# A change to a kernel

A Trainium2 kernel in Tile. Each change is traced through the code before it is run; then its result is given, and at the end why.

## The inputs

From the reference program:

~~~python
D_MODEL = 1024
BATCH = 1
SEQ = 256
DEPTH = 2
HEAD_DIM = 64
A_HEADS = 4
A_CONFIGS = ((128, 1), (512, 4), (2048, 16))
B_HEADS = 4
B_KV_HEADS = 2
B_WINDOW = 128
ROPE_THETA = 150000.0
C_HEADS = 8
C_KV_HEADS = 2
CMP_BLOCK = 32
CMP_STRIDE = 16
CMP_HIDDEN = 256
SEL_BLOCK = 64
SEL_TOPK = 16
C_WINDOW = 512
BLOCK = 128
REL_BUCKETS = 32
REL_MAX_DIST = 2048
D_FF = 4 * D_MODEL
MIX_WIDTH = (A_HEADS + B_HEADS + C_HEADS) * HEAD_DIM
DN_ALPHA = (2 * DEPTH) ** 0.25
DN_BETA = (8 * DEPTH) ** -0.25
LN_EPS = 1e-5
NEG = -1e30
FORCE = 1e4
IN_WIDTHS = (
    A_HEADS * HEAD_DIM, A_HEADS * HEAD_DIM, A_HEADS * HEAD_DIM,
    B_HEADS * HEAD_DIM, B_KV_HEADS * HEAD_DIM, B_KV_HEADS * HEAD_DIM,
    C_HEADS * HEAD_DIM,
    C_KV_HEADS * HEAD_DIM, C_KV_HEADS * HEAD_DIM,
    C_KV_HEADS * HEAD_DIM, C_KV_HEADS * HEAD_DIM,
    C_KV_HEADS * HEAD_DIM, C_KV_HEADS * HEAD_DIM,
    C_HEADS * 3,
)
N_IN = sum(IN_WIDTHS)
_drawn_inputs = setup_inputs
def setup_inputs(seed: int = 0) -> dict:
    key = jax.random.key(seed)
    ks = jax.random.split(key, 16)
    f32 = jnp.float32
    nrm = lambda k, shape, s: jax.random.normal(k, shape, f32) * s
    return {
        "x": nrm(ks[0], (BATCH, SEQ, D_MODEL), 1.0),
        "c": nrm(ks[1], (BATCH, D_MODEL), 1.0),
        "positions": jnp.broadcast_to(jnp.arange(SEQ, dtype=jnp.int32), (BATCH, SEQ)),
        "w_in": nrm(ks[2], (DEPTH, D_MODEL, N_IN), D_MODEL ** -0.5),
        "w_out": nrm(ks[3], (DEPTH, MIX_WIDTH, D_MODEL), DN_BETA * MIX_WIDTH ** -0.5),
        "rel_bias": nrm(ks[4], (REL_BUCKETS, A_HEADS + C_HEADS), 0.2),
        "sinks": nrm(ks[5], (DEPTH, B_HEADS), 1.0),
        "cmp_pos": nrm(ks[6], (DEPTH, 2, CMP_BLOCK, HEAD_DIM), 0.1),
        "cmp_w1": nrm(ks[7], (DEPTH, 2, CMP_BLOCK * HEAD_DIM, CMP_HIDDEN), (CMP_BLOCK * HEAD_DIM) ** -0.5),
        "cmp_w2": nrm(ks[8], (DEPTH, 2, CMP_HIDDEN, HEAD_DIM), CMP_HIDDEN ** -0.5),
        "mlp_w1": nrm(ks[9], (DEPTH, D_MODEL, D_FF), D_MODEL ** -0.5),
        "mlp_w2": nrm(ks[10], (DEPTH, D_FF, D_MODEL), DN_BETA * D_FF ** -0.5),
        "ada_w": nrm(ks[11], (DEPTH, D_MODEL, 6 * D_MODEL), 0.1 * D_MODEL ** -0.5),
        "ada_b": nrm(ks[12], (DEPTH, 6 * D_MODEL), 0.01),
        "ln_g": 1.0 + nrm(ks[13], (DEPTH, 2, D_MODEL), 0.02),
        "ln_b": nrm(ks[14], (DEPTH, 2, D_MODEL), 0.02),
    }
def setup_inputs(seed=0):
    import zlib
    import numpy as np
    out = dict(_drawn_inputs(seed))
    spreads = {}
    factors = {'rel_bias': 4.184, 'sinks': 8.0, 'cmp_pos': 5.082, 'ada_b': 4.644}
    for name, (base, spread) in spreads.items():
        noise = np.random.default_rng([zlib.crc32(name.encode()), seed]).standard_normal(out[name].shape)
        drawn = base * np.exp(spread * noise) if base else spread * noise
        out[name] = __import__('jax').numpy.asarray(drawn.astype(out[name].dtype))
    for name, factor in factors.items():
        out[name] = (out[name] * factor).astype(out[name].dtype)
    return out
~~~

## The kernel

This version passes the check below.

~~~python
import math
from contextlib import ExitStack
import numpy as np
import concourse.bass as bass
import concourse.tile as tile
from concourse import mybir
from concourse._compat import with_exitstack
F32 = mybir.dt.float32
F32R = mybir.dt.float32r
I32 = mybir.dt.int32
AF = mybir.ActivationFunctionType
OP = mybir.AluOpType
AX = mybir.AxisListType
PSUM = bass.MemoryType.PSUM
DRAM = bass.MemoryType.DRAM
S, D, DEPTH, FF, N_IN = 256, 1024, 2, 4096, 2584
KC = D // 128
NCMP = 15
BIG = 1e30
LN_EPS = 1e-5
RT2 = math.sqrt(2.0)
GELU_C = math.sqrt(2.0 / math.pi)
NTOE = 384
_c = lambda o, n=64: list(range(o, o + n))
T_TILES = (
    [_c(1792, 128), _c(1920, 128), _c(2048, 128), _c(2304, 128)]
    + [_c(1280 + 64 * g) + _c(1280 + 64 * (g + 4)) for g in range(4)]
    + [_c(768 + 64 * t) + _c(768 + 64 * (t + 2)) for t in range(2)]
    + [_c(1024, 128), _c(0, 128), _c(128, 128), _c(256, 128), _c(384, 128)]
)
VC_COLS = _c(2176, 128) + _c(2432, 128) + _c(2560, 24)
VAB_COLS = _c(512, 256) + _c(1152, 128)
NVC, NVAB = len(VC_COLS), len(VAB_COLS)
_FIRST = [c for t in T_TILES[:10] for c in t] + VC_COLS
NFIRST = len(_FIRST)
_LATE = [("t10", 0, 8, T_TILES[10]), ("vab0", 0, 4, VAB_COLS), ("vab1", 4, 4, VAB_COLS),
         ("t11", 0, 8, T_TILES[11] + T_TILES[12]), ("t13", 0, 8, T_TILES[13] + T_TILES[14])]
CHUNKS = [[(f"k{k}", k, 1, _FIRST) for k in range(KC)] + _LATE,
          [("vc0", 0, 4, VC_COLS), ("vc1", 4, 4, VC_COLS)]
          + [(f"t{t}", 0, 8, T_TILES[t] + T_TILES[t + 1]) for t in (0, 2, 4, 6, 8)] + _LATE]
CHUNK_OFF = [{}, {}]
for _l in range(DEPTH):
    _o = 0
    for _n, _k0, _nk, _cols in CHUNKS[_l]:
        CHUNK_OFF[_l][_n] = (_o, _nk, len(_cols))
        _o += 128 * _nk * len(_cols)
W_IN_SIZE = _o
MIX_ROWS = ([r for g in range(4) for r in _c(512 + 64 * g) + _c(512 + 64 * (g + 4))]
            + [r for t in range(2) for r in _c(256 + 64 * t) + _c(256 + 64 * (t + 2))]
            + _c(0, 256))
ADA = {1: (1024, 1536, 0, 512), 2: (4096, 4608, 3072, 3584)}
GATE = {3: 2048, 4: 5120}
def _consts():
    i = np.arange(128)
    ident = np.eye(128, dtype=np.float32)
    swap64 = np.zeros((128, 128), np.float32)
    swap64[(i + 64) % 128, i] = 1.0
    swap32 = np.zeros((128, 128), np.float32)
    swap32[i ^ 32, i] = 1.0
    dist = 128 + i[:, None] - np.arange(256)[None, :]
    maskb = np.where((dist >= 0) & (dist <= 127), 0.0, BIG).astype(np.float32)
    q = np.arange(256).reshape(2, 128).T
    valid = (16 * np.arange(16)[None, None, :] + 31 <= q[:, :, None]) & (np.arange(16) < NCMP)
    cmask = np.where(valid, 0.0, BIG).astype(np.float32).reshape(128, 32)
    cval = valid.astype(np.float32).reshape(128, 32)
    half = 32
    freq = (np.float32(150000.0) ** (-np.arange(half, dtype=np.float32) / half)).astype(np.float32)
    frq = freq[i % 32][:, None]
    sgn = np.where(i % 64 < 32, -1.0, 1.0).astype(np.float32)[:, None]
    mhalf = np.full((128, 1), -0.5, np.float32)
    sel = (i[:, None] % 32 == np.arange(32)[None, :]).astype(np.float32)
    vmask = (i[:, None] // 16 == np.arange(8)[None, :]).astype(np.float32)
    return np.concatenate([ident, swap64, swap32, maskb, cmask, cval, frq, sgn, mhalf, sel, vmask], axis=1)
def _onehot():
    d = (NTOE - 1 - 127) - np.arange(NTOE) + 0
    d = 255 - np.arange(NTOE)
    dd = np.maximum(d, 1).astype(np.float32)
    large = 16 + (np.log(dd / 16) / math.log(2048 / 16) * 16).astype(np.int32)
    b = np.where(d < 16, np.maximum(d, 0), np.minimum(large, 31))
    out = np.zeros((33, 2, NTOE), np.float32)
    ok = d >= 0
    for g in range(2):
        out[b[ok], g, np.nonzero(ok)[0]] = -1.0
        out[32, g, ~ok] = BIG
    cnt = ((d <= 128).astype(np.float32) + (d % 4 == 0) + (d % 16 == 0)).astype(np.float32)
    a = np.where(cnt > 0, -np.log(np.maximum(cnt, 1)), BIG)
    out[32, 0] = np.where(ok, a, BIG)
    return out
CO = dict(ident=0, swap64=128, swap32=256, maskb=384, cmask=640, cval=672, frq=704, sgn=705, mhalf=706, sel=707, vmask=739)
NCO = 747
P1 = dict(c=0, ab0=8, sel2=24)
NP1 = 26
P2 = dict(ab=0, ln=48, pos=96, w2=160, sink=672)
NP2 = 680
@with_exitstack
def trunk_kernel(ctx: ExitStack, tc: tile.TileContext, a):
    nc = tc.nc
    pool = lambda name, bufs=1, **k: ctx.enter_context(tc.tile_pool(name=name, bufs=bufs, **k))
    cst = pool("cst")
    big = pool("big")
    raw = pool("raw", 4)
    spl = pool("spl", 4)
    att = pool("att")
    wk = pool("wk", 3)
    sm = pool("sm", 3)
    ps = pool("ps", 2, space=PSUM)
    dr = pool("dr", space=DRAM)
    p1 = cst.tile([128, NP1], F32, name="p1")
    nc.sync.dma_start(p1, a["p1"])
    def rawload(src, n=2048):
        t = raw.tile([128, 2048], F32, name="raw", tag="raw")
        nc.sync.dma_start(t[:, :n], src)
        return t
    def flat(src, off, n):
        return bass.AP(tensor=src.tensor, offset=src.offset + off, ap=[[n, 128], [1, n]])
    co = cst.tile([128, NCO], F32, name="co")
    ident = co[:, 0:128]
    sw64, sw32 = co[:, 128:256], co[:, 256:384]
    cc = lambda k, n: co[:, CO[k]:CO[k] + n]
    p2 = cst.tile([128, NP2], F32, name="p2")
    pp = lambda k, o, n: p2[:, P2[k] + o:P2[k] + o + n]
    se = cst.tile([128, 3, KC], F32, name="se")
    cT = p1[:, 0:KC]
    nc.scalar.activation(se[:, 0], cT, AF.Exp, scale=-1.0)
    nc.vector.tensor_scalar(se[:, 0], se[:, 0], 1.0, None, op0=OP.add)
    nc.vector.reciprocal(se[:, 1], se[:, 0])
    nc.vector.tensor_tensor(se[:, 2], cT, se[:, 1], op=OP.mult)
    silu = se[:, 2]
    crep = cst.tile([128, KC, 32], F32, name="crep")
    nc.vector.tensor_copy(crep, se[:, 2][:, :, None].to_broadcast([128, KC, 32]))
    hT = big.tile([128, 2, KC, S], F32R, name="hT")
    ones = cst.tile([128, 32], F32, name="ones")
    nc.vector.memset(ones, 1.0)
    ROUND = {}
    def gemv_mm(gv, t, kc, j, cols, width, start, stop):
        nc.tensor.matmul(gv[32 * j:32 * j + 32, :width], crep[:, kc, :], t[:, cols:cols + width],
                         start=start, stop=stop, tile_position=(0, 32 * j), skip_group_check=True)
    def parts(t, n):
        hi = spl.tile([128, 1024], F32R, name="whi")[:, :n]
        lo = spl.tile([128, 1024], F32R, name="wlo")[:, :n]
        nc.scalar.activation(hi, t, AF.Copy)
        nc.vector.tensor_tensor(lo, t, hi.bitcast(F32), op=OP.subtract)
        return hi, lo
    def split(t, rows, n):
        out = []
        for i in range(0, rows, 1024 // n):
            step = min(1024 // n, rows - i)
            hi, lo = parts(t[:, i * n:(i + step) * n], step * n)
            out += [(hi[:, k * n:(k + 1) * n], lo[:, k * n:(k + 1) * n]) for k in range(step)]
        return out
    def gemv(l, r, dve=False):
        gate = r in GATE
        w = 256 if gate else 512
        nk = 2 if gate else 1
        if dve:
            acc = [att.tile([128, D], F32, name="qk", tag="qk", bufs=3) for _ in range(1 if gate else 2)]
        else:
            gv = ps.tile([128, 512], F32, name="gv", tag="gv", bufs=1)
        for st in range(KC // nk):
            t = rawload(a["adag"][l, r - 3, st] if gate else a["ada"][l, r - 1, st])
            for k in range(nk):
                kc = st * nk + k
                if dve:
                    for i, ac in enumerate(acc):
                        src = t[:, (k + i) * D:(k + i + 1) * D]
                        if kc == 0:
                            nc.vector.tensor_scalar(ac, src, silu[:, kc:kc + 1], None, op0=OP.mult)
                        else:
                            nc.vector.scalar_tensor_tensor(ac, src, silu[:, kc:kc + 1], ac, op0=OP.mult, op1=OP.add)
                    continue
                for j in range(4):
                    gemv_mm(gv, t, kc, j, (k * 4 + j) * w, w, kc == 0, kc == KC - 1)
            yield
        if dve:
            gv = ps.tile([128, 512], F32, name="gv", tag="gv", bufs=1)
            for j in range(4):
                nc.tensor.matmul(gv[32 * j:32 * j + 32, :w], ones,
                                 acc[j * w // D][:, j * w % D:j * w % D + w], start=True, stop=True,
                                 tile_position=(0, 32 * j), skip_group_check=True)
        rs = wk.tile([128, 512], F32, name="rs", tag="tmp")
        nc.scalar.activation(rs[:, :w], gv[:, :w], AF.Copy)
        if gate:
            abg = wk.tile([128, 512], F32, name="abg", tag="tmp")[:, :256]
            g0 = a["abg"]
            nc.sync.dma_start(abg, bass.AP(tensor=g0.tensor, offset=g0.offset + (l * 2 + r - 3) * D,
                                           ap=[[256, 4], [0, 32], [1, 256]]))
            nc.vector.scalar_tensor_tensor(rs[:, :256], rs[:, :256], 1.0, abg, op0=OP.add, op1=OP.add)
            gd = dr.tile([4, 256], F32, name=f"gd{l}{r}")
            nc.sync.dma_start(gd, rs[0:128:32, :256])
            G = big.tile([128, D], F32, name=f"G{r}")
            nc.sync.dma_start(G, bass.AP(tensor=gd.tensor, offset=gd.offset, ap=[[0, 128], [1, D]]))
            ROUND[l, r] = G
            return
        tp = ps.tile([128, 4, 128], F32, name="tp", tag="pt", bufs=1)
        for i in range(4):
            nc.tensor.transpose(tp[:, i, :], rs[:, i * 128:(i + 1) * 128], ident)
        md = sm.tile([128, 4, 4], F32, name="md")
        ab = {(0, 2): 0, (1, 1): 1, (1, 2): 2}[l, r]
        nc.vector.tensor_tensor(md, tp[:, :, 0:128:32],
                                pp("ab", 16 * ab, 16).rearrange("p (i j) -> p i j", i=4), op=OP.add)
        sb = sm.tile([128, 2, 4, 2], F32, name="sb", bufs=3)
        gam = pp("ln", 16 * ab, 8).rearrange("p (i j) -> p i j", i=4)
        bet = pp("ln", 16 * ab + 8, 8).rearrange("p (i j) -> p i j", i=4)
        nc.vector.scalar_tensor_tensor(sb[:, 0], md[:, :, 0:2], 1.0, gam, op0=OP.add, op1=OP.mult)
        nc.vector.scalar_tensor_tensor(sb[:, 1], md[:, :, 0:2], 1.0, bet, op0=OP.add, op1=OP.mult)
        nc.vector.tensor_tensor(sb[:, 1], sb[:, 1], md[:, :, 2:4], op=OP.add)
        ROUND[l, r] = sb
    fill = []
    def filler(k):
        for _ in range(k):
            while fill:
                try:
                    next(fill[0])
                    break
                except StopIteration:
                    fill.pop(0)
    def first_h(kc):
        gv = ps.tile([128, 512], F32, name="gv", tag="gv", bufs=1)
        t = rawload(a["ada0"][kc])
        for k in range(KC):
            for s in range(2):
                j = 2 * (k % 2) + s
                gemv_mm(gv, t, k, j, (k * 2 + s) * 128, 128, k < 2, k >= KC - 2)
        rs = wk.tile([128, 512], F32, name="rs", tag="tmp")
        nc.scalar.activation(rs[:, :128], gv[:, :128], AF.Copy)
        nc.tensor.matmul(gv[:, 256:258], rs[:, :128], p1[:, 24:26], start=True, stop=True)
        md = sm.tile([128, 2], F32, name="md0")
        nc.vector.scalar_tensor_tensor(md[:, 0:1], gv[:, 256:257], 1.0, p1[:, 8 + 2 * kc:9 + 2 * kc],
                                       op0=OP.add, op1=OP.add)
        nc.vector.tensor_tensor(md[:, 1:2], gv[:, 257:258], p1[:, 9 + 2 * kc:10 + 2 * kc], op=OP.add)
        if kc % 2 == 0:
            nc.sync.dma_start(xT[:, kc:kc + 2], a["xT"][:, kc:kc + 2])
        h32 = wk.tile([128, 512], F32, name="h32", tag="tmp")[:, :S]
        nc.vector.tensor_scalar(h32, xT[:, kc], md[:, 0:1], md[:, 1:2], op0=OP.mult, op1=OP.add)
        nc.scalar.activation(hT[:, 0, kc], h32, AF.Copy)
        nc.vector.tensor_tensor(hT[:, 1, kc], h32, hT[:, 0, kc].bitcast(F32), op=OP.subtract)
    def first_chunk(kc, prs, vs):
        off, _, n = CHUNK_OFF[0][f"k{kc}"]
        t = rawload(flat(a["w_in"][0], off, n), n)
        ws = [parts(t[:, :768], 768), parts(t[:, 768:n], n - 768)]
        for pr, o in enumerate(prs):
            hi, lo = ws[pr // 3]
            for i in range(2):
                c = slice((2 * pr % 6 + i) * 128, (2 * pr % 6 + i + 1) * 128)
                nc.tensor.matmul(o[:, i], hi[:, c], hT[:, 0, kc], start=kc == 0 and i == 0, stop=False,
                                 skip_group_check=True)
                nc.tensor.matmul(o[:, i], hi[:, c], hT[:, 1, kc], start=False, stop=False, skip_group_check=True)
                nc.tensor.matmul(o[:, i], lo[:, c], hT[:, 0, kc], start=False, stop=kc == KC - 1,
                                 skip_group_check=True)
        hi, lo = (w[:, 512:] for w in ws[1])
        for b, o in enumerate(vs):
            v_mm(o, b, kc, hi, lo)
    def wchunk(l, name):
        off, nk, n = CHUNK_OFF[l][name]
        t = rawload(flat(a["w_in"][l], off, nk * n), nk * n)
        return split(t, nk, n)
    def t_pair(w, n=2):
        o = ps.tile([128, n, S], F32, name="mm", tag="mm")
        for i in range(n):
            c = slice(i * 128, (i + 1) * 128)
            for kc in range(KC):
                hi, lo = w[kc]
                nc.tensor.matmul(o[:, i], hi[:, c], hT[:, 0, kc], start=kc == 0, stop=False, skip_group_check=True)
                nc.tensor.matmul(o[:, i], hi[:, c], hT[:, 1, kc], start=False, stop=False, skip_group_check=True)
                nc.tensor.matmul(o[:, i], lo[:, c], hT[:, 0, kc], start=False, stop=kc == KC - 1,
                                 skip_group_check=True)
        return o
    def v_mm(o, b, kc, hi, lo):
        t = slice(b * 128, (b + 1) * 128)
        nc.tensor.matmul(o, hT[:, 0, kc, t], hi, start=kc == 0, stop=False)
        nc.tensor.matmul(o, hT[:, 0, kc, t], lo, start=False, stop=False)
        nc.tensor.matmul(o, hT[:, 1, kc, t], hi, start=False, stop=kc == KC - 1)
    def v_tile(ws, b, n):
        o = ps.tile([128, n], F32, name="mmv", tag="mm")
        for kc in range(KC):
            v_mm(o, b, kc, *ws[kc])
        return o
    def normalise(b, halves, G, lnb, last):
        r = wk.tile([128, D], F32, name="r", bufs=2)
        st = sm.tile([128, 2, 6], F32, name="st")
        for h in range(2):
            s = slice(h * 512, (h + 1) * 512)
            tmp = wk.tile([128, 512], F32, name="tmp", tag="tmp")
            nc.vector.tensor_tensor(tmp, halves[h], G[:, s], op=OP.mult)
            nc.vector.scalar_tensor_tensor(r[:, s], x[:, b, s], RT2, tmp, op0=OP.mult, op1=OP.add)
            nc.vector.bn_stats(st[:, h], r[:, s])
        mv = sm.tile([128, 2], F32, name="mv")
        nc.vector.bn_aggr(mv, st)
        ve = sm.tile([128, 2], F32, name="ve")
        nc.vector.tensor_scalar(ve[:, 0:1], mv[:, 1:2], LN_EPS, None, op0=OP.add)
        nc.gpsimd.tensor_tensor(ve[:, 1:2], ve[:, 0:1], cc("mhalf", 1), op=OP.pow)
        nc.vector.tensor_scalar(r[:, :512], r[:, :512], mv[:, 0:1], ve[:, 1:2], op0=OP.subtract, op1=OP.mult)
        nc.vector.scalar_tensor_tensor(ve[:, 0:1], mv[:, 0:1], -1.0, ve[:, 1:2], op0=OP.mult, op1=OP.mult)
        nc.scalar.activation(r[:, 512:], r[:, 512:], AF.Identity, bias=ve[:, 0:1], scale=ve[:, 1:2])
        eng = nc.vector if last else nc.gpsimd
        for h in range(2):
            s = slice(h * 512, (h + 1) * 512)
            eng.tensor_tensor(x[:, b, s], r[:, s], lnb[:, 0, s], op=OP.mult)
            eng.tensor_tensor(x[:, b, s], x[:, b, s], lnb[:, 1, s], op=OP.add)
            if last:
                nc.sync.dma_start(a["out"][0, b * 128:(b + 1) * 128, s], x[:, b, s])
        return r
    def load_ln(l, s):
        t = big.tile([128, 2, D], F32, name="lnb", bufs=1)
        for i, k in enumerate(("ln_g", "ln_b")):
            src = a[k]
            nc.sync.dma_start(t[:, i], bass.AP(tensor=src.tensor, offset=src.offset + (2 * l + s) * D,
                                               ap=[[0, 128], [1, D]]))
        return t
    def make_h(b, r, sb):
        t = slice(b * 128, (b + 1) * 128)
        for jj in range(2):
            tp = ps.tile([128, 4, 128], F32, name="tp", tag="pt", bufs=1)
            for i in range(4):
                nc.tensor.transpose(tp[:, i, :], r[:, (jj * 4 + i) * 128:(jj * 4 + i + 1) * 128], ident)
            h32 = wk.tile([128, 512], F32, name="h32", tag="tmp")
            h3 = h32.rearrange("p (k t) -> p k t", k=4)
            for i in range(4):
                s_, b_ = sb[:, 0, i, jj:jj + 1], sb[:, 1, i, jj:jj + 1]
                if i % 2:
                    nc.scalar.activation(h3[:, i], tp[:, i], AF.Identity, bias=b_, scale=s_)
                else:
                    nc.vector.tensor_scalar(h3[:, i], tp[:, i], s_, b_, op0=OP.mult, op1=OP.add)
            ks = slice(jj * 4, jj * 4 + 4)
            nc.scalar.activation(hT[:, 0, ks, t], h3, AF.Copy)
            nc.vector.tensor_tensor(hT[:, 1, ks, t], h3, hT[:, 0, ks, t].bitcast(F32), op=OP.subtract)
    bias = cst.tile([128, 12, 256], F32, name="bias")
    cosT = cst.tile([128, S], F32, name="cosT")
    sinT = cst.tile([128, S], F32, name="sinT")
    flip = cst.tile([128, 128], F32, name="flip")
    def bias_rows():
        one = raw.tile([128, 2048], F32, name="raw", tag="raw")
        oh = one[:33, :2 * NTOE].rearrange("p (g n) -> p g n", g=2)
        nc.sync.dma_start(oh, a["oh"])
        nc.sync.dma_start(flip, a["flip"])
        rb = cst.tile([33, 12], F32, name="rb")
        nc.vector.memset(rb, 1.0)
        nc.sync.dma_start(rb[0:32, :], a["rel_bias"])
        out = []
        for g, (h0, n) in enumerate(((0, 4), (4, 8))):
            o = ps.tile([128, 512], F32, name="bt", tag="gv", bufs=1)
            nc.tensor.matmul(o[:n, :NTOE], rb[:, h0:h0 + n], oh[:, g, :], start=True, stop=True)
            v = wk.tile([128, 512], F32, name="bv", tag="tmp")[:8, :NTOE]
            nc.vector.tensor_copy(v[:n], o[:n, :NTOE])
            d = dr.tile([8, NTOE], F32, name=f"bd{g}")
            nc.sync.dma_start(d[:n], v[:n])
            out.append(d)
        return out
    def bias_tables(bd):
        for g, h0, n in ((1, 4, 4), (1, 8, 4), (0, 0, 4)):
            d = bd[g]
            t = new_P().rearrange("p h k -> p (h k)")
            nc.sync.dma_start(t.rearrange("p (h k) -> p h k", h=n),
                              bass.AP(tensor=d.tensor, offset=d.offset + (4 * NTOE if h0 == 8 else 0),
                                      ap=[[1, 128], [NTOE, n], [1, 256]]))
            for i in range(0, n, 2):
                o = ps.tile([128, 512], F32, name="bt", tag="gv", bufs=1)
                nc.tensor.matmul(o, flip, t[:, i * 256:(i + 2) * 256], start=True, stop=True)
                nc.vector.tensor_copy(bias[:, h0 + i:h0 + i + 2, :].rearrange("p h k -> p (h k)"), o)
                yield
    def rope_tables():
        pi32 = att.tile([128, S], I32, name="pi32", tag="pTc", bufs=2)
        src = a["positions"]
        nc.sync.dma_start(pi32, bass.AP(tensor=src.tensor, offset=src.offset, ap=[[0, 128], [1, S]]))
        t = new_P()
        an, k, f = t[:, 0], t[:, 1], t[:, 2]
        nc.vector.tensor_copy(an, pi32)
        nc.vector.tensor_scalar(an, an, cc("frq", 1), None, op0=OP.mult)
        magic = 1.5 * 2 ** 23
        nc.vector.tensor_scalar(k, an, 1.0 / (2 * math.pi), magic, op0=OP.mult, op1=OP.add)
        nc.vector.tensor_scalar(k, k, magic, None, op0=OP.subtract)
        c1 = 6.28125
        c2 = float(np.round((2 * math.pi - c1) * 2 ** 20) / 2 ** 20)
        c3 = 2 * math.pi - c1 - c2
        for c in (c1, c2, c3):
            nc.vector.scalar_tensor_tensor(an, k, -c, an, op0=OP.mult, op1=OP.add)
        nc.vector.scalar_tensor_tensor(f, an, -1.0, an, op0=OP.mult, op1=OP.max)
        nc.vector.tensor_scalar(f, f, -1.0, math.pi / 2, op0=OP.mult, op1=OP.add)
        nc.scalar.activation(cosT, f, AF.Sin)
        nc.vector.tensor_scalar(k, an, -1.0, math.pi, op0=OP.mult, op1=OP.add)
        nc.vector.tensor_tensor(f, an, k, op=OP.min)
        nc.vector.tensor_scalar(k, an, -1.0, -math.pi, op0=OP.mult, op1=OP.add)
        nc.vector.tensor_tensor(f, f, k, op=OP.max)
        nc.scalar.activation(sinT, f, AF.Sin)
        nc.vector.tensor_scalar(sinT, sinT, cc("sgn", 1), None, op0=OP.mult)
    def softmax_head(s, P, mask, init, negm, den):
        nc.vector.tensor_tensor_reduce(out=P, in0=s, in1=mask, scale=1.0, scalar=init,
                                       op0=OP.add, op1=OP.min, accum_out=negm)
        nc.scalar.activation(P, P, AF.Exp, bias=negm, scale=-1.0, accum_out=den)
    def scale_P(act, P, by):
        if act:
            nc.scalar.activation(P, P, AF.Copy, scale=by)
        else:
            nc.vector.tensor_scalar(P, P, by, None, op0=OP.mult)
    def transposed(P, kb):
        tp = ps.tile([128, 4, 128], F32, name="tp", tag="pt", bufs=1)
        for g in range(4):
            nc.tensor.transpose(tp[:, g, :], P[:, g, kb * 128:(kb + 1) * 128], ident)
        pT = att.tile([128, 512], F32, name="pT", bufs=3)
        nc.scalar.activation(pT, tp.rearrange("p g q -> p (g q)"), AF.Copy)
        return pT
    def new_P():
        return att.tile([128, 4, S], F32, name="P", bufs=3)
    def mixed(MX, chunk, n, src, cnt):
        for i in range(0, cnt, 2):
            m = MX[(chunk + i) // 2]
            hi = m[:, 0, :, n * 128:(n + 1) * 128]
            lo = m[:, 1, :, n * 128:(n + 1) * 128]
            s3 = src[:, i:i + 2]
            nc.scalar.activation(hi, s3, AF.Copy)
            nc.vector.tensor_tensor(lo, s3, hi.bitcast(F32), op=OP.subtract)
    def attn_c(n, qC, KK, KCT, vtok, vcr, gt, MX):
        nk = 128 * (n + 1)
        qs = slice(n * 128, (n + 1) * 128)
        sc = ps.tile([128, 4, 2, 16], F32, name="sc", tag="sc")
        for g in range(4):
            nc.tensor.matmul(sc[:, g], qC[g][:, qs], KCT, start=True, stop=True)
        t = att.tile([128, 8, 16], F32, name="cs")
        bc = lambda v: v[:, None, :].to_broadcast([128, 8, NCMP])
        rc = lambda v: v[:, :, None].to_broadcast([128, 8, NCMP])
        mrow = cc("cmask", 32)[:, n * 16:n * 16 + NCMP]
        vrow = cc("cval", 32)[:, n * 16:n * 16 + NCMP]
        ct = t[:, :, :NCMP]
        sx = sm.tile([128, 3, 8], F32, name="sx")
        nc.vector.tensor_tensor(ct, sc.rearrange("p g k c -> p (g k) c")[:, :, :NCMP], bc(mrow), op=OP.add)
        nc.vector.tensor_reduce(sx[:, 0], ct, axis=AX.X, op=OP.min)
        nc.vector.tensor_tensor(ct, ct, rc(sx[:, 0]), op=OP.subtract)
        nc.scalar.activation(ct, ct, AF.Exp, scale=-1.0)
        nc.vector.tensor_tensor(ct, ct, bc(vrow), op=OP.mult)
        nc.vector.tensor_reduce(sx[:, 1], ct, axis=AX.X, op=OP.add)
        nc.vector.tensor_scalar(sx[:, 1], sx[:, 1], 1e-30, None, op0=OP.max)
        nc.vector.reciprocal(sx[:, 2], sx[:, 1])
        nc.vector.tensor_tensor(sx[:, 2].rearrange("p (g k) -> p g k", k=2),
                                sx[:, 2].rearrange("p (g k) -> p g k", k=2),
                                gt[:, n, 0:24:3].rearrange("p (k g) -> p g k", k=2), op=OP.mult)
        nc.vector.tensor_tensor(PC[:, :, :NCMP], ct, rc(sx[:, 2]), op=OP.mult)
        acc = ps.tile([128, 4, 128], F32, name="acc", tag="acc")
        accf = acc.rearrange("p g q -> p (g q)")
        for kv in range(2):
            hs = slice(64 * kv, 64 * kv + 64)
            P = [new_P(), new_P()]
            sx = sm.tile([128, 3, 2, 4], F32, name="sxt")
            for g in range(4):
                s = ps.tile([128, 2, nk], F32, name="s", tag="sc")
                nc.tensor.matmul(s, qC[g][hs, qs], KK[hs, :, :nk], start=True, stop=True)
                for br in range(2):
                    softmax_head(s[:, br], P[br][:, g, :nk], bias[:, 4 + 4 * kv + g, 256 - nk:], BIG,
                                 sx[:, 0, br, g:g + 1], sx[:, 1, br, g:g + 1])
            nc.vector.reciprocal(sx[:, 2], sx[:, 1])
            for br in range(2):
                nc.vector.tensor_tensor(sx[:, 2, br], sx[:, 2, br],
                                        gt[:, n, 12 * kv + 1 + br:12 * kv + 12:3], op=OP.mult)
                for g in range(4):
                    scale_P(br, P[br][:, g, :nk], sx[:, 2, br, g:g + 1])
                for kb in range(n + 1):
                    pT = transposed(P[br], kb)
                    nc.tensor.matmul(accf[hs], vtok[:, kb, 128 * br + 64 * kv:128 * br + 64 * kv + 64], pT,
                                     start=br == 0 and kb == 0, stop=False, skip_group_check=True)
        tp = ps.tile([128, 4, 128], F32, name="tp", tag="pt", bufs=1)
        nc.tensor.transpose(tp[:, 0, :], PC.rearrange("p h c -> p (h c)"), ident)
        pTc = att.tile([128, 256], F32, name="pTc", tag="pTc", bufs=2)
        pTc = pTc[:, :128]
        nc.scalar.activation(pTc, tp[:, 0, :], AF.Copy)
        for g in range(4):
            nc.tensor.matmul(acc[:, g, :], vcr[:, g].rearrange("p k d -> p (k d)"), pTc, start=False, stop=g == 3,
                             skip_group_check=True)
        mixed(MX, 0, n, acc, 4)
    def attn_ab(n, which, q_of, k_of, vcols, vtok, MX, l):
        nk = 128 * (n + 1)
        qs = slice(n * 128, (n + 1) * 128)
        P = new_P()
        sx = sm.tile([128, 4, 4], F32, name="sxt2")
        for pr in range(2):
            s = ps.tile([128, 2, nk], F32, name="s", tag="sc")
            hs = (2 * pr, 2 * pr + 1) if which == "b" else (pr, pr + 2)
            for e, h in enumerate(hs):
                nc.tensor.matmul(s[:, e], q_of(h)[:, qs], k_of(h)[:, :nk], start=True, stop=True)
            for e, h in enumerate(hs):
                if which == "a":
                    m, init = bias[:, h, 256 - nk:], BIG
                else:
                    m, init = cc("maskb", 256)[:, 256 - nk:], nsink[l][:, h:h + 1]
                softmax_head(s[:, e], P[:, h, :nk], m, init, sx[:, 0, h:h + 1], sx[:, 1, h:h + 1])
        if which == "b":
            nc.vector.tensor_tensor(sx[:, 3], sx[:, 0], pp("sink", 4 * l, 4), op=OP.add)
            nc.scalar.activation(sx[:, 3], sx[:, 3], AF.Exp)
            nc.vector.tensor_tensor(sx[:, 1], sx[:, 1], sx[:, 3], op=OP.add)
        nc.vector.reciprocal(sx[:, 2], sx[:, 1])
        for h in range(4):
            scale_P(h % 2, P[:, h, :nk], sx[:, 2, h:h + 1])
        pTs = [transposed(P, kb) for kb in range(n + 1)]
        acc = ps.tile([128, 2, 128], F32, name="acc2", tag="acc")
        if which == "b":
            for kb in range(n + 1):
                for kv in range(2):
                    nc.tensor.matmul(acc.rearrange("p g q -> p (g q)")[64 * kv:64 * kv + 64],
                                     vtok[:, kb, vcols + 64 * kv:vcols + 64 * kv + 64],
                                     pTs[kb][:, 256 * kv:256 * kv + 256], start=kb == 0, stop=kb == n,
                                     skip_group_check=True)
            mixed(MX, 4, n, acc, 2)
        else:
            for pr in range(2):
                for e in range(2):
                    h = 2 * pr + e
                    for kb in range(n + 1):
                        nc.tensor.matmul(acc[64 * e:64 * e + 64, pr, :],
                                         vtok[:, kb, vcols + 64 * h:vcols + 64 * h + 64],
                                         pTs[kb][:, 128 * h:128 * h + 128], start=kb == 0, stop=kb == n,
                                         skip_group_check=True)
            mixed(MX, 6, n, acc, 2)
    PC = cst.tile([128, 8, 16], F32, name="PC")
    nc.vector.memset(PC, 0.0)
    KCT = cst.tile([128, 2, 16], F32, name="KCT")
    nc.vector.memset(KCT, 0.0)
    nsink = [cst.tile([128, 4], F32, name=f"nsink{l}") for l in range(DEPTH)]
    def compress(l, ct):
        Fs = new_P().rearrange("p g k -> p (g k)").rearrange("p (i c a b) -> p i c a b", i=2, c=16, a=2)
        nc.vector.memset(Fs.rearrange("p i c a b -> p (i c a) b")[:, :, NCMP:], 0.0)
        v = att.tile([128, 4, 32], F32, name="u", bufs=1)
        for i in range(2):
            sw = ps.tile([128, S], F32, name="sw", tag="pt", bufs=1)
            nc.tensor.matmul(sw, sw64, ct[:, i], start=True, stop=True)
            F = Fs[:, i]
            pos = pp("pos", (2 * l + i) * 16, 16)
            for kv in range(2):
                for par in range(2):
                    hs = slice(64 * par, 64 * par + 64)
                    src = (ct[:, i] if kv == par else sw)[hs]
                    view = bass.AP(tensor=src.tensor, offset=src.offset + par,
                                ap=[src.ap[0], [2, 16], [16, NCMP]])
                    nc.vector.tensor_tensor(F[hs, :, kv, :NCMP], view, pos[hs, :, None].to_broadcast([64, 16, NCMP]),
                                            op=OP.add)
            o = ps.tile([128, S], F32, name="cp", tag="acc")
            for half in range(2):
                t = rawload(a["cmp_w1"][l, i, half])
                for c in range(8):
                    ch = half * 8 + c
                    j = ch % 4
                    nc.tensor.matmul(o[32 * j:32 * j + 32], F[:, ch].rearrange("p a b -> p (a b)"), t[:, c * 256:(c + 1) * 256],
                                     start=ch < 4, stop=ch >= 12, skip_group_check=True, tile_position=(0, 32 * j))
            pt = att.tile([128, S], F32, name="cpt", bufs=1)
            nc.scalar.activation(pt, o, AF.Copy)
            hid = ps.tile([128, 2, 32], F32, name="hid", tag="sc")
            for half in range(2):
                nc.tensor.matmul(hid[:, half], pt[:, half * 128:(half + 1) * 128], cc("sel", 32),
                                 start=True, stop=True)
            nc.vector.tensor_copy(v[:, 2 * i:2 * i + 2], hid)
        w = att.tile([128, 4, 32], F32, name="uw", bufs=1)
        nc.vector.tensor_tensor(w, v, v, op=OP.mult)
        nc.vector.tensor_scalar(w, w, 0.044715, 1.0, op0=OP.mult, op1=OP.add)
        nc.vector.tensor_tensor(w, w, v, op=OP.mult)
        nc.scalar.activation(w, w, AF.Tanh, scale=GELU_C)
        gK = att.tile([128, 2, 32], F32, name="gK", bufs=1)
        nc.vector.scalar_tensor_tensor(gK, w[:, 0:2], 1.0, v[:, 0:2], op0=OP.add, op1=OP.mult)
        gV = att.tile([128, 2, 4, 32], F32, name="gV", bufs=1)
        for half in range(2):
            rep = lambda z: z[:, 2 + half, None, :].to_broadcast([128, 4, 32])
            nc.vector.scalar_tensor_tensor(gV[:, half], rep(w), 1.0, rep(v), op0=OP.add, op1=OP.mult)
        w2 = pp("w2", l * 256, 256).rearrange("p (i h n) -> p i h n", i=2, h=2)
        o = ps.tile([128, 64], F32, name="cv", tag="sc")
        for kv in range(2):
            hs = slice(64 * kv, 64 * kv + 64)
            for half in range(2):
                nc.tensor.matmul(o[hs, :16], w2[:, 0, half], gK[:, half, 16 * kv:16 * kv + 16],
                                 start=half == 0, stop=half == 1, skip_group_check=True)
        for kv in range(2):
            hs = slice(64 * kv, 64 * kv + 64)
            nc.vector.tensor_scalar(KCT[hs, kv, :NCMP], o[hs, :NCMP], 0.5, None, op0=OP.mult)
        o = ps.tile([128, 64], F32, name="cv2", tag="sc")
        for half in range(2):
            nc.tensor.matmul(o, gV[:, half].rearrange("p g c -> p (g c)"), w2[:, 1, half],
                             start=half == 0, stop=half == 1)
        vcr = att.tile([128, 4, 2, 64], F32, name="vcr", bufs=1)
        nc.vector.scalar_tensor_tensor(vcr.rearrange("p g k d -> p (g k) d"), o[:, None, :].to_broadcast([128, 8, 64]),
                                       0.5, cc("vmask", 8)[:, :, None].to_broadcast([128, 8, 64]),
                                       op0=OP.mult, op1=OP.mult)
        return vcr
    def rope(o, n, scale):
        t = att.tile([128, 2, S], F32, name="ct", tag="ct")[:, :n]
        nc.scalar.activation(t, o, AF.Copy, scale=scale)
        r = att.tile([128, n, S], F32, name=f"rp{n}")
        for i in range(n):
            sw = ps.tile([128, S], F32, name="sw", tag="pt", bufs=1)
            nc.tensor.matmul(sw, sw32, t[:, i], start=True, stop=True)
            nc.vector.tensor_tensor(r[:, i], sw, sinT, op=OP.mult)
            nc.vector.tensor_tensor(t[:, i], t[:, i], cosT, op=OP.mult)
            nc.vector.tensor_tensor(r[:, i], r[:, i], t[:, i], op=OP.add)
        return r
    def qk():
        return att.tile([128, 4, S], F32, name="qk", tag="qk", bufs=3)
    QS = -0.125
    xT = big.tile([128, KC, S], F32, name="x", tag="x")
    prs = [ps.tile([128, 2, S], F32, name="mm", tag=t, bufs=1 if t == "pt" else None)
           for t in ("pt", "sc", "sc", "mm", "mm")]
    vs = [ps.tile([128, NVC], F32, name="mmv", tag="acc") for _ in range(2)]
    btab = iter(())
    for kc in range(KC + 1):
        if kc < KC:
            first_h(kc)
        if kc:
            first_chunk(kc - 1, prs, vs)
        if kc == 2:
            nc.sync.dma_start(co, a["co"])
        if kc == 3:
            bd = bias_rows()
        if kc == 4:
            nc.sync.dma_start(p2, a["p2"])
            btab = bias_tables(bd)
        next(btab, None)
    for _ in btab:
        pass
    for l in range(DEPTH):
        nc.vector.tensor_scalar(nsink[l], pp("sink", 4 * l, 4), -1.0, None, op0=OP.mult)
    fill += [gemv(0, 3), gemv(0, 2)]
    x = None
    for l in range(DEPTH):
        vc = att.tile([128, 2, 256], F32, name="vc")
        gt = att.tile([128, 2, 24], F32, name="gt")
        def vc_out(b, o):
            nc.scalar.activation(vc[:, b], o[:, :256], AF.Copy)
            nc.scalar.activation(gt[:, b], o[:, 256:], AF.Exp, scale=-1.0)
        ct = att.tile([128, 2, S], F32, name="ct", tag="ct")
        KK = att.tile([128, 2, S], F32, name="KK")
        qC = qk()
        if l == 0:
            nc.scalar.activation(ct, prs[0], AF.Copy)
            nc.scalar.activation(KK, prs[1], AF.Copy)
            nc.scalar.activation(qC[:, 0:2], prs[2], AF.Copy, scale=QS)
            nc.scalar.activation(qC[:, 2:4], prs[3], AF.Copy, scale=QS)
            for b in range(2):
                vc_out(b, vs[b])
            rope_tables()
            vcr = compress(l, ct)
            bq = rope(prs[4], 2, QS)
        else:
            make_h(0, rr[0], ROUND[l, 1])
            ws = wchunk(l, "vc0") + wchunk(l, "vc1")
            vc_out(0, v_tile(ws, 0, NVC))
            normalise_b1()
            make_h(1, rr[1], ROUND[l, 1])
            vc_out(1, v_tile(ws, 1, NVC))
            nc.scalar.activation(ct, t_pair(wchunk(l, "t0")), AF.Copy)
            nc.scalar.activation(KK, t_pair(wchunk(l, "t2")), AF.Copy)
            vcr = compress(l, ct)
            for i in range(2):
                nc.scalar.activation(qC[:, 2 * i:2 * i + 2], t_pair(wchunk(l, f"t{4 + 2 * i}")), AF.Copy, scale=QS)
        nc.vector.tensor_scalar(gt, gt, 1.0, None, op0=OP.add)
        nc.vector.reciprocal(gt, gt)
        MX = [att.tile([128, 2, 2, S], F32R, name="mx", bufs=4) for _ in range(4)]
        qCs = [qC[:, g] for g in range(4)]
        attn_c(0, qCs, KK, KCT, vc, vcr, gt, MX)
        attn_c(1, qCs, KK, KCT, vc, vcr, gt, MX)
        if l:
            bq = rope(t_pair(wchunk(l, "t8")), 2, QS)
        bk = rope(t_pair(wchunk(l, "t10"), 1), 1, 1.0)[:, 0]
        filler(2)
        ws = wchunk(l, "vab0") + wchunk(l, "vab1")
        vab = att.tile([128, 2, NVAB], F32, name="vab")
        for b in range(2):
            nc.scalar.activation(vab[:, b], v_tile(ws, b, NVAB), AF.Copy)
        filler(2)
        qa = qk()
        nc.scalar.activation(qa[:, 0:2], t_pair(wchunk(l, "t11")), AF.Copy, scale=QS)
        nc.scalar.activation(qa[:, 2:4], t_pair(wchunk(l, "t13")), AF.Copy)
        for n in range(2):
            attn_ab(n, "b", lambda h: bq[64 * (h // 2):64 * (h // 2) + 64, h % 2],
                    lambda h: bk[64 * (h // 2):64 * (h // 2) + 64], 256, vab, MX, l)
            filler(2)
        for n in range(2):
            attn_ab(n, "a", lambda h: qa[64 * (h % 2):64 * (h % 2) + 64, h // 2],
                    lambda h: qa[64 * (h % 2):64 * (h % 2) + 64, 2 + h // 2], 0, vab, MX, l)
            filler(2)
        if l == 0:
            x = big.tile([128, 2, D], F32, name="x", tag="x")
            nc.sync.dma_start(x, a["x"])
        filler(100)
        lnb = load_ln(l, 0)
        accs = [[ps.tile([128, 512], F32, name="wo", tag=t) for _ in range(2)] for t in ("mm", "sc")]
        WO = []
        def wo(b, c2):
            for k in range(2):
                c = 2 * c2 + k
                hi, lo = WO[c]
                mh, ml = MX[c2][:, 0, k, b * 128:(b + 1) * 128], MX[c2][:, 1, k, b * 128:(b + 1) * 128]
                for h in range(2):
                    s = slice(h * 512, h * 512 + 512)
                    o = accs[b][h]
                    nc.tensor.matmul(o, mh, hi[:, s], start=c == 0, stop=False)
                    nc.tensor.matmul(o, mh, lo[:, s], start=False, stop=False)
                    nc.tensor.matmul(o, ml, hi[:, s], start=False, stop=c == 7)
        for c2 in range(2):
            WO.extend(split(rawload(a["w_out"][l, c2]), 2, 1024))
            for b in range(2):
                wo(b, c2)
        for c2 in range(2, 4):
            WO.extend(split(rawload(a["w_out"][l, c2]), 2, 1024))
        for c2 in range(2, 4):
            wo(0, c2)
        rr = [normalise(0, accs[0], ROUND[l, 3], lnb, False), None]
        fill.append(gemv(l, 4))
        filler(100)
        for c2 in range(2, 4):
            wo(1, c2)
        make_h(0, rr[0], ROUND[l, 2])
        rr[1] = normalise(1, accs[1], ROUND[l, 3], lnb, False)
        NG = FF // 256
        W1, W2, FT = {}, {}, {}
        def load_w1(g):
            W1[g] = split(rawload(a["mlp_w1"][l, g]), 8, 256)
        def new_f():
            return att.tile([128, 2, 2, S], F32R, name="mx", bufs=4)
        def m1_rows(g, b):
            if b == 0:
                load_w1(g)
                FT[g] = new_f()
            o = ps.tile([128, 256], F32, name="mmv", tag="mm")
            for kc in range(KC):
                v_mm(o, b, kc, *W1[g][kc])
            t = wk.tile([128, 512], F32, name="fr", tag="tmp")
            nc.scalar.activation(t[:, :256], o, AF.Relu)
            nc.scalar.activation(t[:, 256:], t[:, :256], AF.Square)
            tp = ps.tile([128, 4, 128], F32, name="tp", tag="gv", bufs=1)
            for i in range(2):
                nc.tensor.transpose(tp[:, i], t[:, 256 + i * 128:384 + i * 128], ident)
            ts = slice(b * 128, (b + 1) * 128)
            nc.scalar.activation(FT[g][:, 0, :, ts], tp[:, :2], AF.Copy)
            nc.vector.tensor_tensor(FT[g][:, 1, :, ts], tp[:, :2], FT[g][:, 0, :, ts].bitcast(F32), op=OP.subtract)
        def m1(g):
            load_w1(g)
            f = FT[g] = new_f()
            o = t_pair(W1[g])
            rs = new_P().rearrange("p (a k) t -> p a k t", a=2)
            nc.scalar.activation(rs[:, 0], o, AF.Relu)
            nc.scalar.activation(rs[:, 1], rs[:, 0], AF.Square)
            nc.scalar.activation(f[:, 0], rs[:, 1], AF.Copy)
            nc.vector.tensor_tensor(f[:, 1], rs[:, 1], f[:, 0].bitcast(F32), op=OP.subtract)
        def m2(g, b):
            if g not in W2:
                W2[g] = split(rawload(a["mlp_w2"][l, g]), 2, 1024)
            f = FT[g]
            t = slice(b * 128, (b + 1) * 128)
            for h in range(2):
                o = accs[b][h]
                s = slice(h * 512, h * 512 + 512)
                for i in range(2):
                    hi, lo = W2[g][i]
                    first, lastk = g == 0 and i == 0, g == NG - 1 and i == 1
                    nc.tensor.matmul(o, f[:, 0, i, t], hi[:, s], start=first, stop=False)
                    nc.tensor.matmul(o, f[:, 0, i, t], lo[:, s], start=False, stop=False)
                    nc.tensor.matmul(o, f[:, 1, i, t], hi[:, s], start=False, stop=lastk)
        EARLY = 2
        for g in range(EARLY):
            m1_rows(g, 0)
        if l == 0:
            fill.append(gemv(1, 1, True))
        make_h(1, rr[1], ROUND[l, 2])
        for g in range(EARLY):
            m1_rows(g, 1)
        lnb = load_ln(l, 1)
        accs = [[ps.tile([128, 512], F32, name="m2", tag=t) for _ in range(2)] for t in ("acc", "sc")]
        for g in range(NG - 2):
            if g + 2 < NG:
                m1(g + 2)
            m2(g, 0)
            m2(g, 1)
            filler(1)
        filler(100)
        last = l == DEPTH - 1
        for g in (NG - 2, NG - 1):
            m2(g, 0)
        rr = [normalise(0, accs[0], ROUND[l, 4], lnb, last), None]
        if not last:
            fill += [gemv(1, 3), gemv(1, 2)]
            filler(6)
        for g in (NG - 2, NG - 1):
            m2(g, 1)
        def normalise_b1(accs=accs, lnb=lnb, l=l, last=last):
            rr[1] = normalise(1, accs[1], ROUND[l, 4], lnb, last)
        if last:
            normalise_b1()
def _layout(i):
    np32 = lambda v: np.ascontiguousarray(v)
    x, c = np.asarray(i["x"])[0], np.asarray(i["c"])[0]
    w_in, w_out = np.asarray(i["w_in"]), np.asarray(i["w_out"])
    ada_w, ada_b = np.asarray(i["ada_w"]), np.asarray(i["ada_b"])
    ln_g, ln_b = np.asarray(i["ln_g"]), np.asarray(i["ln_b"])
    o = {}
    o["xT"] = x.T.reshape(KC, 128, S).transpose(1, 0, 2).copy()
    o["x"] = x.reshape(2, 128, D).transpose(1, 0, 2)
    o["positions"] = np.asarray(i["positions"]).reshape(1, S)
    o["co"], o["oh"], o["flip"] = _consts(), _onehot(), np.eye(128, dtype=np.float32)[::-1]
    o["rel_bias"] = np.asarray(i["rel_bias"])
    parts = []
    for l in range(DEPTH):
        for _, k0, nk, cols in CHUNKS[l]:
            w = w_in[l][k0 * 128:(k0 + nk) * 128][:, cols]
            parts.append(w.reshape(nk, 128, len(cols)).transpose(1, 0, 2).ravel())
    o["w_in"] = np.concatenate(parts).reshape(DEPTH, W_IN_SIZE)
    o["w_out"] = w_out[:, MIX_ROWS].reshape(DEPTH, 4, 2, 128, D).transpose(0, 1, 3, 2, 4).reshape(DEPTH, 4, 128, 2 * D)
    w1 = np.asarray(i["mlp_w1"])
    o["mlp_w1"] = w1.reshape(DEPTH, KC, 128, 16, 256).transpose(0, 3, 2, 1, 4).reshape(DEPTH, 16, 128, 2048)
    w2 = np.asarray(i["mlp_w2"])
    o["mlp_w2"] = w2.reshape(DEPTH, 16, 2, 128, D).transpose(0, 1, 3, 2, 4).reshape(DEPTH, 16, 128, 2048)
    o["cmp_w1"] = (np.asarray(i["cmp_w1"]).reshape(DEPTH, 2, 2, 8, 128, 256).transpose(0, 1, 2, 4, 3, 5)
                   .reshape(DEPTH, 2, 2, 128, 2048))
    ada = np.stack([np.stack([np.stack([ada_w[l][:, s:s + 512] for s in ADA[r]], 1) for r in (1, 2)])
                    for l in range(DEPTH)])
    o["ada"] = ada.reshape(DEPTH, 2, KC, 128, 2048)
    gat = np.stack([np.stack([ada_w[l][:, GATE[r]:GATE[r] + D] for r in (3, 4)]) for l in range(DEPTH)])
    o["adag"] = gat.reshape(DEPTH, 2, 4, 2, 128, D).transpose(0, 1, 2, 4, 3, 5).reshape(DEPTH, 2, 4, 128, 2048)
    f0 = np.stack([ada_w[0][:, D:2 * D], ada_w[0][:, :D]], 1).reshape(KC, 128, 2, KC, 128)
    o["ada0"] = f0.transpose(3, 1, 0, 2, 4).reshape(KC, 128, 2048)
    o["abg"] = np.stack([np.stack([ada_b[l][GATE[r]:GATE[r] + D] for r in (3, 4)]) for l in range(DEPTH)])
    ab0 = np.stack([ada_b[0][D:2 * D].reshape(KC, 128), ada_b[0][:D].reshape(KC, 128)], 1)
    i_ = np.arange(128)[:, None]
    sel2 = ((i_ % 32 == 0) & (i_ // 32 % 2 == np.arange(2)[None, :])).astype(np.float32)
    p1 = [c.reshape(KC, 128).T, ab0.reshape(16, 128).T, sel2]
    o["p1"] = np.concatenate(p1, 1)
    p2 = []
    for l, r in ((0, 2), (1, 1), (1, 2)):
        v = np.stack([ada_b[l][s:s + 512].reshape(4, 128) for s in ADA[r]], 1)
        p2.append(v.reshape(16, 128).T)
    for l, s in ((0, 0), (0, 1), (1, 0)):
        for v in (ln_g, ln_b):
            p2.append(v[l, s].reshape(2, 4, 128).transpose(1, 0, 2).reshape(8, 128).T)
    p2.append(np.asarray(i["cmp_pos"]).reshape(DEPTH * 2 * 16, 128).T)
    p2.append(np.asarray(i["cmp_w2"]).reshape(DEPTH, 2, 2, 128, 64).transpose(3, 0, 1, 2, 4).reshape(128, 512))
    p2.append(np.broadcast_to(np.asarray(i["sinks"]).reshape(1, 8), (128, 8)))
    o["p2"] = np.concatenate(p2, 1)
    o["ln_g"], o["ln_b"] = ln_g, ln_b
    return {k: np32(v) for k, v in o.items()}
def kernel(**inputs):
    import concourse.bacc as _bacc
    from concourse.bass_utils import run_bass_kernel_spmd as _run
    nc = _bacc.Bacc("TRN2", target_bir_lowering=False, num_devices=1)
    arrays, args = {}, {}
    for name, v in _layout(inputs).items():
        arrays[f"in_{name}_dram"] = v
        args[name] = nc.dram_tensor(f"in_{name}_dram", v.shape, mybir.dt.from_np(v.dtype), kind="ExternalInput").ap()
    args["out"] = nc.dram_tensor("out_0_dram", (1, S, D), F32, kind="ExternalOutput").ap()
    with tile.TileContext(nc) as tc:
        trunk_kernel(tc, args)
    r = _run(nc, [arrays], core_ids=[0])
    return r.results[0]["out_0_dram"]
~~~

## The check

Each version is built for the chip and then run in the instruction-level simulator with its race detector on. The run must end, and the outputs must be finite and agree with the reference within bounds. A version can fail by a data race, a semaphore race, a deadlock, NaN or inf, wrong values, a read of memory that it has not written, or a refusal by the build. The simulator fills memory that was never written with NaN and refuses most reads of bytes that still belong to an earlier tile. Tile gives a tile its slot at its first write; tiles of one tag take their slots in the order in which the code first writes them, while other ready work may be reordered; a deadlock over slots is found when the kernel is built. The race detector takes semaphore waits and drains, with what follows from them, as order. Queue order serves between TensorE's matmuls and transposes, except in the row-tile case below; on another engine it does not order a compute instruction's write after an earlier compute instruction's read, whatever the distance. It also counts as data races, when nothing orders them, two engines on one PSUM bank and 32-partition quadrant, reads included; two matmuls from different row tiles of one tiling mode into one bank and quadrant; and two Pool instructions in which different Q7 cores both read or both write the same 16 partitions, the cores being counted from each operand's start partition. A wait on an engine's compute instruction covers its earlier compute instructions. Most reads of SBUF or PSUM bytes last written under another tensor's name are refused, padding included.

## Change 1, to the kernel above

~~~diff
--- before.py
+++ after.py
@@ -148,7 +148,7 @@
             hi, lo = parts(t[:, i * n:(i + step) * n], step * n)
             out += [(hi[:, k * n:(k + 1) * n], lo[:, k * n:(k + 1) * n]) for k in range(step)]
         return out
-    def gemv(l, r, dve=False):
+    def gemv(l, r, dve=False, early=0):
         gate = r in GATE
         w = 256 if gate else 512
         nk = 2 if gate else 1
@@ -156,8 +156,13 @@
             acc = [att.tile([128, D], F32, name="qk", tag="qk", bufs=3) for _ in range(1 if gate else 2)]
         else:
             gv = ps.tile([128, 512], F32, name="gv", tag="gv", bufs=1)
+        ahead = []
         for st in range(KC // nk):
-            t = rawload(a["adag"][l, r - 3, st] if gate else a["ada"][l, r - 1, st])
+            load = lambda i: rawload(a["adag"][l, r - 3, i] if gate else a["ada"][l, r - 1, i])
+            if st == 0 and early:
+                ahead += [load(i) for i in range(early)]
+                yield
+            t = ahead[st] if st < len(ahead) else load(st)
             for k in range(nk):
                 kc = st * nk + k
                 if dve:
@@ -633,10 +638,11 @@
             vcr = compress(l, ct)
             bq = rope(prs[4], 2, QS)
         else:
+            normalise_b1()
             make_h(0, rr[0], ROUND[l, 1])
             ws = wchunk(l, "vc0") + wchunk(l, "vc1")
             vc_out(0, v_tile(ws, 0, NVC))
-            normalise_b1()
+            filler(7)
             make_h(1, rr[1], ROUND[l, 1])
             vc_out(1, v_tile(ws, 1, NVC))
             nc.scalar.activation(ct, t_pair(wchunk(l, "t0")), AF.Copy)
@@ -697,12 +703,12 @@
         for c2 in range(2, 4):
             wo(0, c2)
         rr = [normalise(0, accs[0], ROUND[l, 3], lnb, False), None]
-        fill.append(gemv(l, 4))
-        filler(100)
+        fill.append(gemv(l, 4, early=4))
+        filler(1)
         for c2 in range(2, 4):
             wo(1, c2)
+        rr[1] = normalise(1, accs[1], ROUND[l, 3], lnb, False)
         make_h(0, rr[0], ROUND[l, 2])
-        rr[1] = normalise(1, accs[1], ROUND[l, 3], lnb, False)
         NG = FF // 256
         W1, W2, FT = {}, {}, {}
         def load_w1(g):
@@ -719,7 +725,7 @@
             t = wk.tile([128, 512], F32, name="fr", tag="tmp")
             nc.scalar.activation(t[:, :256], o, AF.Relu)
             nc.scalar.activation(t[:, 256:], t[:, :256], AF.Square)
-            tp = ps.tile([128, 4, 128], F32, name="tp", tag="gv", bufs=1)
+            tp = ps.tile([128, 4, 128], F32, name="tp", tag="pt", bufs=1)
             for i in range(2):
                 nc.tensor.transpose(tp[:, i], t[:, 256 + i * 128:384 + i * 128], ident)
             ts = slice(b * 128, (b + 1) * 128)
@@ -751,6 +757,7 @@
         EARLY = 2
         for g in range(EARLY):
             m1_rows(g, 0)
+        filler(100)
         if l == 0:
             fill.append(gemv(1, 1, True))
         make_h(1, rr[1], ROUND[l, 2])
@@ -770,8 +777,8 @@
             m2(g, 0)
         rr = [normalise(0, accs[0], ROUND[l, 4], lnb, last), None]
         if not last:
-            fill += [gemv(1, 3), gemv(1, 2)]
-            filler(6)
+            fill += [gemv(1, 3, early=4), gemv(1, 2)]
+            filler(1)
         for g in (NG - 2, NG - 1):
             m2(g, 1)
         def normalise_b1(accs=accs, lnb=lnb, l=l, last=last):
~~~

### Trace

1. Hunks in order.
- `gemv` gains `early=0`. `ahead = []`, the lambda `load` and one added `yield` touch tag `raw` (bufs 4) and the number of generator steps.
- At l=1, `normalise_b1()` moves before `make_h(0, ...)`. `filler(7)` stands in its old place. Touched: tags `r` (bufs 2), `tmp` (3), `gv` (1), `pt` (1), `raw`.
- After `wo(0, c2)`: `gemv(l, 4, early=4)` with `filler(1)` instead of 100. `normalise(1)` now comes before `make_h(0)`.
- The `tp` of `m1_rows` moves from tag `gv` to tag `pt`. Both have one buffer of one bank.
- `filler(100)` is added after the first `m1_rows` loop.
- At the end of the layer: `gemv(1, 3, early=4)` with `filler(1)` instead of 6.

2. Generator trips. For a gate, `nk = 2`, so `KC // nk = 4`. With `early=4` the first `next` issues four loads, `load(0)` to `load(3)`, and yields. The next four trips take `ahead[0]` to `ahead[3]`, since `st < len(ahead)` holds for 0..3; `load(st)` is never called again. The source is `a["adag"][l, r - 3, i]` with i = 0..3, inside the shape (2, 2, 4, 128, 2048). With `early=0`, `ahead` is empty and every trip calls `load(st)` as before. The parameter `i` of the lambda is its own and does not meet the `i` of `for i, ac in enumerate(acc)`. Values are unchanged.

3. Raw slots at the gate for r = 4. The four ahead tiles take all four slots once the raws of `w_out` are free. The raws of c2 = 2, 3 are read only by `parts`, which needs `whi`/`wlo` slots. The parts of c2 = 0, 1 were last read by `wo(b, 0)` and `wo(b, 1)`, which stand earlier. So the ahead loads get their slots. The following `wo(1, 2)` and `wo(1, 3)` read parts already split and need no raw.

4. Does `load_w1(0)` deadlock? `m1_rows(0, 0)` calls `rawload`, the fifth raw tile. It needs the slot of `ahead[0]`, whose readers are the `gemv_mm` calls issued by `filler(100)`, later in the code than both `load_w1` calls. First writes within one tag keep code order, and other ready work may be reordered, so the question is what those matmuls wait for.
- Operands: `crep` (written at the start) and `ahead[st]` (its DMA precedes `load_w1` on the SP queue).
- Output: `gv`, tag `gv`, bufs 1. Its first write must follow the earlier `gv` tiles.
- Earlier `gv` tiles for l=0: `gemv(0, 3)` and `gemv(0, 2)`, both finished by the older `filler(100)` before `load_ln`. For l=1: `gemv(1, 3)` and `gemv(1, 2)`, finished by the same place.
- The `m1_rows` tiles no longer use `gv`. With the old tag, `tp` of `m1_rows(0, 0)` would be written first, it needs W1, and W1 needs the raw slot: a cycle. The line `tag="pt", bufs=1` removes that edge.
The 32 gemv matmuls are therefore ready without any part of `m1_rows`. They release the four slots, and W1 then loads. The matmuls of `m1_rows` are not ready meanwhile and cannot hold the scheduler's choice of TensorE work. The slot cycle does not close.

5. SP queue. Could a waiting W1 load block a DMA that the gemv matmuls need? Code order has the ahead loads first. The DMAs of `abg`, `gd` and `G` belong to the tail of the generator, after the matmuls, and no raw release depends on them. Nothing circular.

6. Tag `tmp`, three slots. The order is now: `tmp` of `normalise(1)`, `h32` of `make_h(0)`, `fr` of `m1_rows(0, 0)` and `(1, 0)`, then `rs` and `abg` of gemv. `fr` waits for W1, which waits for the gemv matmuls and for `wo(1, 2)` and `wo(1, 3)`, which use no `tmp`. `rs` comes after. It holds `gv` a while, but the next `gv` tile is that of `gemv(1, 1, True)`, later still. Closed.

7. Tag `pt`, one slot. Order: two `tp` of `make_h(0)`, `tp` of `m1_rows(0, 0)` and `(1, 0)`, two of `make_h(1)`, then two more. Each is read only by the copies right after it, and none of those needs a later `pt` tile. The readers `FT[g][:, 0, :, ts]` and `FT[g][:, 1, :, ts]` write tag `mx`. Its four MX slots free after `wo(1, 3)`, which is earlier. The shape [128, 4, 128] F32 is 2048 bytes, one bank, as before.

8. Spl slots. W1[0] and W1[1] are 8 rows of 256, two parts each, so four of four, held until `m1_rows(g, 1)`. The added `filler(100)` runs a non-dve gemv, which calls no `parts`. `gemv(1, 1, True)` is appended after that filler and first steps in the g loop: 8 yields, then its tail, within 14 trips plus `filler(100)`. No slot conflict.

9. End of layer 0. `filler(1)` issues four raw loads of `gemv(1, 3)`. `m2(14, 1)` and `m2(15, 1)` use W2 already split. Layer 1 then calls `normalise_b1()`, `make_h(0)`, `wchunk(1, "vc0")` and `"vc1"`: raw tiles five and six, waiting for `ahead[0]` and `ahead[1]`. The releasing matmuls are in `filler(7)`, later. They write the `gv` tile after that of `gemv(1, 1)`, whose reader `rs` stands earlier. Nothing in `make_h`, `v_tile` (tag `mm`) or `vc_out` uses `gv`. As in step 4, they are ready.

10. `filler(7)` by hand: nexts 1 to 4 run st = 0..3 of `gemv(1, 3)`. Next 5 runs its tail, pops it, and runs st = 0 of `gemv(1, 2)`. Nexts 6 and 7 run st = 1, 2. Five more trips come from the later `filler(2)` calls, and `filler(100)` guards the tail. The open `gv` accumulator meets no other `gv` tile, since attention uses `sc`, `acc` and `pt`. `G3` is first rewritten after `normalise(1, ..., ROUND[0, 3])`, its last reader.

11. Are ROUND entries present when read? `ROUND[l, 4]`: set by the new `filler(100)`, read after the g loop. `ROUND[1, 1]`: set before the end of layer 0, read by `make_h(0, rr[0], ...)`. `ROUND[1, 3]` and `ROUND[1, 2]`: set by `filler(7)` and the later `filler(2)` calls, before `load_ln(1, 0)`. `ROUND[l, 2]` is read in `make_h(0)` after it was set. No KeyError.

12. Swapped `normalise`. `r` has bufs 2, and both r tiles now live together before `make_h(0)` reads the first. The two of the previous stage were last read by an earlier `make_h(0)` and `make_h(1)`. Two slots suffice. `normalise_b1` binds `accs`, `lnb` and `l` as defaults, and `rr` is still the layer 0 list. Its PSUM inputs are the two `sc` tiles, completed by `m2(15, 1)`. `lnb` (bufs 1) is reloaded only at `load_ln(1, 0)`. It writes `x[:, 1]`, which `make_h` does not read.

13. PSUM bits and row tiles. `gemv_mm` writes quadrants 32j with K = 128, column tiles only. The Trainium skill's PSUM page says bits clear per bank and quadrant, and each j starts its own quadrant once, at `kc == 0`. The bank is the tile's alone, so interleaving with other matmuls clears nothing of it. The transposes now in `pt` are full 128-row operations. Cross-engine accesses stay within tiles, whose dependencies Tile waits on.

14. Weighing. The riskiest new access is `load_w1(0)` (and `wchunk(1, "vc0")`), which needs a raw slot released by matmuls written later in the code. It is closed because those matmuls need only `crep`, loaded raws and a `gv` bank that `m1_rows` left through `tag="pt"`. What remains is that the scheduler must really hoist them. Values are those of the passing version. The forecast is a pass, with deadlock the main alternative.

Verdict before the run: it passes the check (chance of passing: 80 in 100).

### Result

The version passed the check.

## Why change 1 passed

A near version deadlocked:

~~~text
DeadlockException: Deadlock detected!
Tile raw_1942 (needed by I-1943, InstDMACopy from kernel.py::112) is waiting for a slot of tag 'raw' (without tag= or offset=, a tile's tag is its name) of pool 'raw' (bufs=4); all of that tag's slots are held by raw_1864, raw_1866, raw_1868, raw_1870.
Tile tp_2083 (needed by I-2084, InstMatmult from kernel.py::320) is waiting for a slot of tag 'pt' of pool 'ps' (bufs=1); all of that tag's slots are held by tp_2071.
Tile lnb_5069 (needed by I-5070, InstDMACopy from kernel.py::312) is waiting for a slot of tag 'lnb' (without tag= or offset=, a tile's tag is its name) of pool 'big' (bufs=1); all of that tag's slots are held by lnb_2161.
[cut]
~~~

From that version to this one:

~~~diff
--- before.py
+++ after.py
@@ -726,5 +726,5 @@
             nc.scalar.activation(t[:, :256], o, AF.Relu)
             nc.scalar.activation(t[:, 256:], t[:, :256], AF.Square)
-            tp = ps.tile([128, 4, 128], F32, name="tp", tag="gv", bufs=1)
+            tp = ps.tile([128, 4, 128], F32, name="tp", tag="pt", bufs=1)
             for i in range(2):
                 nc.tensor.transpose(tp[:, i], t[:, 256 + i * 128:384 + i * 128], ident)
~~~

The place most likely to break is `gemv(l, 4, early=4)`. Its first step loads all four `raw` slots, and the `gemv_mm` calls that release them are written after `m1_rows(0, 0)`, whose `load_w1` needs a fifth `raw` tile. Those matmuls need only `crep`, the loaded tiles and the one-slot tag `gv`. With the `tp` of `m1_rows` in `tag="pt"`, no `m1_rows` tile stands before them in `gv`, so they can run ahead and free `raw`.

The near version keeps that `tp` in `tag="gv"`. Tiles of one tag are first written in code order, so the `gv` tile of `gemv` waits behind `tp`, `tp` waits for the matmuls on W1, W1 waits for `raw`, and `raw` waits for `gemv`.

The message fits: `raw_1942` waits while `raw_1864`, `raw_1866`, `raw_1868` and `raw_1870` hold every slot. These are likely the W1 load and the four early gate loads. The `tp_2083` line (likely `make_h(1)`, with its `h32` queued in `tmp` behind the stuck `fr`) and the `lnb_5069` line look like followers. The `gv` line is not among those printed. The deciding rule is the stated slot order of Tile together with the code. The deadlock is found at build, so nothing reaches a chip.

The trace in hindsight. Step 4 decided it: it names `load_w1(0)` as the fifth `raw` tile, builds the cycle that the old tag would have made, and shows that `tag="pt", bufs=1` removes the edge. The near version's deadlock bears that out. The recounts hold: four early loads, 32 gate matmuls, four of four `spl` slots in step 8, and in step 10 `filler(7)` ending after st = 2 of `gemv(1, 2)` with five trips left and twelve available. The doubt left in step 14, whether the scheduler "must really hoist them", is settled by the pass, both for `load_w1(0)` and for `wchunk(1, "vc0")`. Both rested on the stated reordering of ready work.

To carry over. When prefetches take every slot of a tag and their consumers are written after another request for that tag, check that the consumers share no other tag with tiles written between them that depend on the blocked request; here the one-slot PSUM tag `gv` decided it.
